# A change to a kernel

A Trainium2 kernel in Tile. Each change is traced through the code before it is run; then its result is given, and at the end why.

## The inputs

From the reference program:

~~~python
D_MODEL = 1024
BATCH = 1
SEQ = 512
DEPTH = 1
CHUNK = 64
Q_BLOCK = 128
EPS = 1e-6
FOX_HEADS = 4
FOX_DIM = 128
GDN_HEADS = 4
GDN_DK = 128
GDN_DV = 128
GDN_CONV = 4
SB_HEADS = 4
SB_DIM = 128
MEM_TOKENS = 256
MEM_HEADS = 4
MEM_DIM = 128
D_FF = 2816
FFN_CONV = 3
N_BRANCH = 3
FOX_W = FOX_HEADS * FOX_DIM
GDN_KW = GDN_HEADS * GDN_DK
GDN_VW = GDN_HEADS * GDN_DV
SB_W = SB_HEADS * SB_DIM
MEM_W = MEM_HEADS * MEM_DIM
IN_SPLITS = (
    FOX_W, FOX_W, FOX_W, FOX_HEADS,
    GDN_KW, GDN_KW, GDN_VW, GDN_HEADS, GDN_HEADS, GDN_VW,
    SB_W, SB_W, SB_W,
    N_BRANCH * D_MODEL,
)
N_IN = sum(IN_SPLITS)
kernel_name = "hybrid_fox_gdn_stickbreak_encoder"
~~~

The reference program's inputs, by name, type and shape:

~~~text
x: float32 [1, 512, 1024]
mem: float32 [1, 256, 1024]
norm_mix: float32 [1, 1024]
w_in: float32 [1, 1024, 8204]
fox_fbias: float32 [1, 4]
fox_qnorm: float32 [1, 128]
fox_knorm: float32 [1, 128]
gdn_conv: float32 [1, 4, 1536]
gdn_a_log: float32 [1, 4]
gdn_dt_bias: float32 [1, 4]
gdn_onorm: float32 [1, 128]
gate_bias: float32 [1, 3072]
w_oa: float32 [1, 512, 1024]
w_ob: float32 [1, 512, 1024]
w_oc: float32 [1, 512, 1024]
w_out: float32 [1, 1024, 1024]
norm_xq: float32 [1, 1024]
norm_mem: float32 [1, 1024]
w_mq: float32 [1, 1024, 512]
w_mkv: float32 [1, 1024, 1024]
mq_norm: float32 [1, 128]
mk_norm: float32 [1, 128]
w_mo: float32 [1, 512, 1024]
norm_ffn: float32 [1, 1024]
w_up: float32 [1, 1024, 5632]
ffn_conv: float32 [1, 3, 5632]
ffn_conv_b: float32 [1, 5632]
w_down: float32 [1, 2816, 1024]
~~~

## The kernel

This version passes the check below.

~~~python
import math
from contextlib import ExitStack
import numpy as np
import concourse.bass as bass
import concourse.tile as tile
from concourse import mybir
F32 = mybir.dt.float32
F32R = mybir.dt.float32r
BF16 = mybir.dt.bfloat16
AF = mybir.ActivationFunctionType
ALU = mybir.AluOpType
AX = mybir.AxisListType
P = 128
DB, MB, GB = 3, 3, 2
WB = (3, 2, 2)
DEFERRED = ("gk", "gq")
CROSS = "k0 q0 k1 q1 w0 k2 q2 w1 k3 q3 w2 w3 v"
ORDER = """K Q N V q R k v p0 F0 p1 F1 f0 S0 p2 S1 F2 p3 f1 e s0 S2 F3 z l f2 n0 n1 S3 n2 n3 n4 n5 f3 s1 s2
s3 n6 a0 a1 n7 c0 y0 y1 y2 y3 c1 b0 b1"""
D = 1024
T = 512
KC = D // P
M = 256
DFF = 2816
NF = DFF // P
H = 4
C = 64
EPS = 1e-6
NEG = -1e30
SCALE = P ** -0.5
COLS = {}
_n = 0
for _name, _w in (("norm_mix", 8), ("norm_mem", 8), ("norm_xq", 8), ("norm_ffn", 8),
                  ("fox_q", 1), ("fox_k", 1), ("mq", 1), ("mk", 1), ("onorm", 1),
                  ("gate_bias", 24), ("gdn_conv", 48), ("ffn_conv", 132), ("ffn_conv_b", 44),
                  ("row_bias", 1), ("row_alog", 1), ("row_sign", 1), ("eps", 1)):
    COLS[_name] = _n
    _n += _w
NCOLS = _n
CONST = {}
_n = 0
for _name, _w in (("ident", P), ("tri", P), ("mask_t", P), ("blk", 4), ("blk_low", 4), ("blk_up", 4)):
    CONST[_name] = (_n, _w)
    _n += _w
NCONST = _n
UNITS = {}
_n = 0
for _name, _w in (("gk", 4), ("gq", 4), ("rows", 1), ("gv", 4), ("f", 12), ("s", 12), ("gate0", 8), ("woa", 4),
                  ("gate2", 8), ("woc", 4), ("gz", 4), ("gate1", 8), ("wob", 4),
                  ("wout", 8), ("mq", 4), ("mk", 4), ("mv", 4), ("mo", 4), ("up", 44), ("down", 22)):
    UNITS[_name] = _n
    _n += _w
NUNITS = _n
def build(nc, tc, ctx, x_t, mem_t, w, cols_d, const_d, unit_d, out_t, dbg=None):
    cp = ctx.enter_context(tc.tile_pool(name="cp", bufs=1))
    wp = ctx.enter_context(tc.tile_pool(name="wp", bufs=3))
    sp = ctx.enter_context(tc.tile_pool(name="sp", bufs=2))
    pd = ctx.enter_context(tc.tile_pool(name="pd", bufs=DB, space=bass.MemoryType.PSUM))
    pm = ctx.enter_context(tc.tile_pool(name="pm", bufs=MB, space=bass.MemoryType.PSUM))
    pg = ctx.enter_context(tc.tile_pool(name="pg", bufs=GB, space=bass.MemoryType.PSUM))
    V, S, G, PE = nc.vector, nc.scalar, nc.gpsimd, nc.tensor
    pool = {}
    def tiles_of(which, tag, bufs, shape=(T,)):
        def alloc(name, dt=F32, n=None):
            return pool[which].tile([P, *(shape if n is None else (n,))], dt, tag=tag, name=name, bufs=bufs)
        return alloc
    work = tiles_of("work", "n", 4)
    awork = tiles_of("work", "w", 8)
    vwork = tiles_of("work", "v", 2)
    gwork = tiles_of("gdn", "gw", 7)
    gkeep = tiles_of("gdn", "gk", 18)
    atile = tiles_of("attn", "a", 16)
    hquad = tiles_of("h", "h", 4, (4, T))
    xquad = tiles_of("late", "xr", 2, (4, T))
    ztile = tiles_of("cross", "z", 18)
    nwork = tiles_of("cross", "zn", 12)
    zquad = tiles_of("cross", "zq", 4, (4, T))
    hidden = tiles_of("hidden", "hid", 2 * NF)
    ptile = tiles_of("pair", "p", 13)
    def dense_ps(name):
        return pd.tile([P, T], F32, tag="d", name=name)
    def misc_ps(name):
        return pm.tile([P, T], F32, tag="m", name=name)
    def gdn_ps(name):
        return pg.tile([P, T], F32, tag="g", name=name)
    def dump(name, ap):
        if dbg is not None and name in dbg:
            nc.sync.dma_start(dbg[name], ap)
    def exp_ln_tables():
        tc.keep_in_program_order(S.preload_act_table_set("natural_log_exp_and_others"))
    def in_one_go(after, tiles, func):
        with tc.issue_after(after.ins), tc.high_priority():
            for t in tiles:
                S.activation(t, t, func)
            exp_ln_tables()
    cols = cp.tile([P, NCOLS], F32, tag="cols", name="cols")
    const = cp.tile([P, NCONST], F32, tag="const", name="const")
    def col(name, i=0, lo=0, hi=P):
        return cols[lo:hi, COLS[name] + i:COLS[name] + i + 1]
    def cst(name):
        o, n = CONST[name]
        return const[:, o:o + n]
    eps = col("eps")
    gains = cols[:, COLS["fox_q"]:COLS["onorm"] + 1]
    ident = cst("ident")
    ones = cp.tile([P, P], F32, tag="ones", name="ones")
    ones_r = cp.tile([P, P], F32R, tag="ones_r", name="ones_r")
    units = {}
    def load_unit(u):
        raw = wp.tile([P, 1024], F32, tag="wraw", name=f"wraw{u}", bufs=WB[0])
        nc.sync.dma_start(raw, w[u])
        return raw
    def split_unit(u):
        raw = units.pop(u) if u in units else load_unit(u)
        hi = wp.tile([P, 1024], F32R, tag="whi", name=f"whi{u}", bufs=WB[1])
        lo = wp.tile([P, 1024], F32R, tag="wlo", name=f"wlo{u}", bufs=WB[2])
        S.activation(hi, raw, AF.Copy)
        V.tensor_tensor(lo, raw, hi.bitcast(F32), ALU.subtract)
        return hi, lo
    def split(src, alloc, name):
        hi = alloc(name + "h", F32R)
        lo = alloc(name + "l", F32R)
        S.activation(hi, src, AF.Copy)
        V.tensor_tensor(lo, src, hi.bitcast(F32), ALU.subtract)
        return hi, lo
    def split_scaled(src, hi, lo, g):
        S.activation(hi, src, AF.Copy, scale=g)
        V.scalar_tensor_tensor(lo, src, g, hi.bitcast(F32), ALU.mult, ALU.subtract)
        return hi, lo
    def mm3(ps, unit, blocks, xs, first, last):
        hi, lo = unit
        for i, (b, (xh, xl)) in enumerate(zip(blocks, xs)):
            PE.matmul(ps, hi[:, b], xh, start=first and i == 0, stop=False)
            PE.matmul(ps, hi[:, b], xl, start=False, stop=False)
        for i, (b, (xh, _)) in enumerate(zip(blocks, xs)):
            PE.matmul(ps, lo[:, b], xh, start=False, stop=last and i == len(xs) - 1)
    def block(i, n=P):
        return slice(i * P, i * P + n)
    def project(u, xs, name, n=T):
        ps = dense_ps(name)
        mm3(ps[:, :n], split_unit(u), [block(k) for k in range(KC)], xs, True, True)
        return ps
    def project_tokens(u, xs, name, nt):
        ps = [dense_ps(f"{name}{t}") for t in range(nt)]
        for g in range(4):
            hi, lo = split_unit(u + g)
            for t in range(nt):
                for q in range(2):
                    kc = 2 * g + q
                    s = slice(q * T, q * T + T)
                    b = slice(t * P, t * P + P)
                    xh, xl = xs[kc][0][:, b], xs[kc][1][:, b]
                    PE.matmul(ps[t], xh, hi[:, s], start=kc == 0, stop=False)
                    PE.matmul(ps[t], xh, lo[:, s], start=False, stop=False)
                    PE.matmul(ps[t], xl, hi[:, s], start=False, stop=kc == KC - 1)
        return ps
    def project_heads(u, ys, name, n=4):
        for g in range(n):
            unit = split_unit(u + g)
            for q in range(2):
                ps = dense_ps(f"{name}{2 * g + q}")
                mm3(ps, unit, [block(4 * q + k) for k in range(4)], ys, True, True)
                yield 2 * g + q, ps
    def rsqrt(ps, name, scale, n=T, work=work):
        a = work(name + "a", F32, n)
        b = work(name + "b", F32, n)
        S.activation(a, ps, AF.Ln, bias=eps, scale=scale)
        S.activation(a, a, AF.Exp, scale=-0.5)
        S.activation(b, a, AF.Square, scale=math.sqrt(scale))
        V.scalar_tensor_tensor(b, ps, EPS / scale, b, ALU.add, ALU.mult)
        V.scalar_tensor_tensor(a, b, -3.0, a, ALU.add, ALU.mult)
        return a
    def head_norm(src, name, scale, n=T, work=work, psum=misc_ps, light=False):
        sq = work(name + "s", F32, n)
        S.activation(sq, src, AF.Square)
        ps = psum(name + "p")
        if light:
            PE.matmul(ps[:, :n], ones, sq, start=True, stop=True)
        else:
            hi, lo = split(sq, lambda name, dt: work(name, dt, n), name)
            PE.matmul(ps[:, :n], ones_r, hi, start=True, stop=False)
            PE.matmul(ps[:, :n], ones_r, lo, start=False, stop=True)
        return rsqrt(ps[:, :n], name, scale, n, work)
    def sum_squares(tiles, name, eng, n=T):
        acc = work(name + "0", F32, n)
        S.activation(acc, tiles[0], AF.Square)
        for i, t in enumerate(tiles[1:]):
            sq = work(f"{name}{i + 1}", F32, n)
            S.activation(sq, t, AF.Square)
            eng.tensor_tensor(acc, acc, sq, ALU.add)
        return acc
    def load_mem(name, alloc):
        out = []
        for k in range(4):
            t = alloc(f"{name}{k}")
            nc.sync.dma_start(t, mem_t[:, k])
            out += [t[:, :M], t[:, M:]]
        return out
    def split_mem(tiles, name, alloc):
        out = []
        for k in range(0, KC, 2):
            hi = alloc(f"{name}h{k}", F32R)
            lo = alloc(f"{name}l{k}", F32R)
            for q in range(2):
                s = slice(q * M, q * M + M)
                out.append(split_scaled(tiles[k + q], hi[:, s], lo[:, s], col("norm_mem", k + q)))
        return out
    def open_pool(name, stack):
        pool[name] = stack.enter_context(tc.tile_pool(name=name, bufs=1))
    open_pool("h", ctx)
    open_pool("work", ctx)
    mixing = ExitStack()
    open_pool("attn", mixing)
    open_pool("pair", mixing)
    gdn_stage = ExitStack()
    open_pool("gdn", gdn_stage)
    nc.sync.dma_start(cols, cols_d)
    hs = []
    for k in range(KC):
        t = ptile(f"x{k}")
        nc.sync.dma_start(t, x_t[:, k])
        hs.append(t)
        if k in (0, 2, 5):
            u = UNITS["gk"] + len(units)
            units[u] = load_unit(u)
    nc.sync.dma_start(const, const_d)
    exp_ln_tables()
    V.tensor_scalar(gains, gains, -0.5, None, ALU.mult)
    G.memset(ones, 1.0)
    V.tensor_copy(ones_r, ones)
    xs, acc = [], None
    for k in range(KC):
        sq = work(f"xsq{k}")
        S.activation(sq, hs[k], AF.Square)
        xs.append(split_scaled(hs[k], gkeep(f"xh{k}", F32R), gkeep(f"xl{k}", F32R), col("norm_mix", k)))
        if acc is not None:
            V.tensor_tensor(sq, sq, acc, ALU.add)
        acc = sq
    ps = misc_ps("xps")
    PE.matmul(ps, ones, acc, start=True, stop=True)
    r_x = cp.tile([P, T], F32, tag="rh", name="r_x")
    V.tensor_scalar(r_x, rsqrt(ps, "rx", 1.0 / D), -0.5, None, ALU.mult)
    gl = cp.tile([P, H, 8], F32, tag="gl", name="gl")
    egl = cp.tile([P, H, 8], F32, tag="egl", name="egl")
    ident_b = cp.tile([P, P], BF16, tag="identb", name="identb")
    V.tensor_copy(ident_b, ident)
    mkt = cp.tile([P, P], BF16, tag="mkt", name="mkt")
    V.tensor_copy(mkt, cst("mask_t"))
    mkt2 = mkt[:, None, :].to_broadcast([P, 4, P])
    def v4(t):
        return t.rearrange("p (a b) -> p a b", a=4)
    def normalize():
        for k in range(KC):
            if k % 4 == 0:
                two = hquad(f"hh{k // 4}", F32R), hquad(f"hl{k // 4}", F32R)
            hi, lo = two[0][:, k % 4], two[1][:, k % 4]
            t = hs[k]
            V.scalar_tensor_tensor(t, t, col("norm_mix", k), r_x, ALU.mult, ALU.mult)
            S.activation(hi, t, AF.Copy)
            V.tensor_tensor(lo, t, hi.bitcast(F32), ALU.subtract)
            hs[k] = hi, lo
    conv = {}
    raws = {}
    def project_conv(g):
        raws[g] = []
        for h in range(H):
            u = UNITS[g] + h
            t = atile(f"{g}u{h}")
            if g in DEFERRED:
                V.tensor_tensor(t, project(u, xs, f"{g}{h}"), r_x, ALU.mult)
            else:
                S.activation(t, project(u, hs, f"{g}{h}"), AF.Copy)
            raws[g].append(t)
    def convolve(g, base):
        conv[g] = cs = [ptile(f"{g}{h}") for h in range(H)]
        for h in range(H):
            t, c, w = raws[g][h], conv[g][h], 4 * (base + h)
            last = S.activation(c, t, AF.Copy, scale=col("gdn_conv", w + 3))
            for i in (1, 2, 3):
                V.scalar_tensor_tensor(c[:, i:], t[:, :T - i], col("gdn_conv", w + 3 - i), c[:, i:], ALU.mult, ALU.add)
        in_one_go(last, cs, AF.Silu)
    R = 96
    rh = rl = None
    rc = cp.tile([P, 4, 3, H], F32, tag="rcol", name="rcol")
    ngc = cp.tile([P, 4, H], F32, tag="ngc", name="ngc")
    beta = cp.tile([P, 4, H], F32, tag="beta", name="beta")
    bege = cp.tile([P, 4, H], F32, tag="bege", name="bege")
    tail = cp.tile([P, 4, H], F32, tag="tail", name="tail")
    def scalars():
        nonlocal rh, rl
        ps = dense_ps("rows")
        mm3(ps[:R, :], split_unit(UNITS["rows"]), [block(k, R) for k in range(KC)], hs, True, True)
        u1 = work("rows_u")
        u2 = work("rows_e")
        msk = work("rows_m")
        ncoef = cp.tile([P, 1], F32, tag="ncoef", name="ncoef")
        G.memset(msk[0:32], 1.0)
        G.memset(msk[32:64], 0.0)
        G.memset(msk[64:96], 1.0)
        G.memset(msk[64:96, 0::C], 0.0)
        V.tensor_scalar(u1[:R], ps[:R, :], col("row_bias", 0, 0, R), col("row_sign", 0, 0, R), ALU.add, ALU.mult)
        S.activation(u2[:R], u1[:R], AF.Abs)
        S.activation(u2[:R], u2[:R], AF.Exp, scale=-1.0)
        S.activation(u2[:R], u2[:R], AF.Ln, bias=1.0)
        V.scalar_tensor_tensor(u1[:R], u1[:R], 0.0, u2[:R], ALU.max, ALU.add)
        S.activation(ncoef[:R], col("row_alog", 0, 0, R), AF.Exp)
        V.tensor_scalar(u1[:R], u1[:R], ncoef[:R], -1.0, ALU.mult, ALU.mult)
        rows = work("rows")
        V.tensor_tensor_scan(rows[:R], msk[:R], u1[:R], 0.0, ALU.mult, ALU.add)
        dump("rows", rows[:R])
        rh = cp.tile([P, T], F32R, tag="rh", name="rh")
        rl = cp.tile([P, T], F32R, tag="rl", name="rl")
        S.activation(rh[:R], rows[:R], AF.Copy)
        V.tensor_tensor(rl[:R], rows[:R], rh[:R].bitcast(F32), ALU.subtract)
        ps = misc_ps("rcol")
        for t in range(4):
            PE.transpose(ps[:, t * R:t * R + R], rows[:R, t * P:t * P + P], ident[:R, :R])
        V.tensor_copy(rc, ps[:, :4 * R].rearrange("p (a b c) -> p a b c", a=4, b=3)[:, :, :, :H])
        V.tensor_scalar(ngc, rc[:, :, 2], -1.0, None, ALU.mult)
        S.activation(beta, rc[:, :, 1], AF.Exp)
        V.tensor_tensor(bege, rc[:, :, 1], rc[:, :, 2], ALU.add)
        S.activation(bege, bege, AF.Exp)
    def select(ps, kind, h, stop=True):
        sel = sp.tile([P, P], F32R, tag="sel", name=f"sel_{kind}{h}")
        def unit(r):
            return ident[:R, r:r + 1].to_broadcast([R, P])
        if kind == "-c":
            V.tensor_scalar(sel[:R], unit(h), -1.0, None, ALU.mult)
        else:
            V.tensor_copy(sel[:R], unit(64 + h))
        PE.matmul(ps, sel[:R], rh[:R], start=True, stop=False)
        PE.matmul(ps, sel[:R], rl[:R], start=False, stop=stop)
    def blocks(name):
        return gwork(name).rearrange("p (a b) -> p a b", a=16)
    comp = blocks("comp")
    comp_low = blocks("comp_low")
    G.memset(comp_low, 0.0)
    atts = [gkeep(f"att{i}") for i in range(2)]
    prep = []
    def prep_head(h):
        cq, ck, cv = (conv[g][h] for g in ("gq", "gk", "gv"))
        rk = head_norm(ck, f"gkn{h}", 1.0, work=gwork, psum=gdn_ps, light=True)
        V.scalar_tensor_tensor(ck, ck, -0.5, rk, ALU.mult, ALU.mult)
        rq = head_norm(cq, f"gqn{h}", 1.0, work=gwork, psum=gdn_ps, light=True)
        V.scalar_tensor_tensor(cq, cq, -0.5 * SCALE, rq, ALU.mult, ALU.mult)
        q, k = cq, ck
        pt = gdn_ps(f"pt{h}")
        select(pt, "g", h)
        qg = gkeep(f"qg{h}")
        S.activation(qg, pt, AF.Exp)
        V.tensor_copy(gl[:, h, :], pt[:, C - 1::C])
        PE.matmul(v4(pt), ident_b, mkt2, start=False, stop=True, skip_group_check=True)
        et = gwork(f"et{h}")
        for t in range(4):
            s = slice(t * P, t * P + P)
            S.activation(et[:, s], pt[:, s], AF.Exp, bias=ngc[:, t, h:h + 1])
        S.activation(egl[:, h, :], gl[:, h, :], AF.Exp)
        for f in range(2):
            b = slice(f * C, f * C + C)
            V.tensor_tensor(tail[b, :, h], gl[b, h, f::2], rc[b, :, 2, h], ALU.subtract)
        S.activation(tail[:, :, h], tail[:, :, h], AF.Exp)
        pk = gdn_ps(f"pk{h}")
        pq = gdn_ps(f"pq{h}")
        for t in range(4):
            s = slice(t * P, t * P + P)
            PE.matmul(pk[:, s], k[:, s], k[:, s], start=True, stop=True)
            PE.matmul(pq[:, s], k[:, s], q[:, s], start=True, stop=True)
        hh = slice(4 * h, 4 * h + 4)
        for m in range(4):
            b = slice(m * 32, m * 32 + 32)
            V.tensor_tensor(comp[b, hh, :], v4(pk)[b, :, b], v4(et)[b, :, b], ALU.mult)
            if m % 2 == 0:
                c = slice(m * 32 + 32, m * 32 + 64)
                V.tensor_tensor(comp_low[b, hh, :], v4(pk)[b, :, c], v4(et)[b, :, c], ALU.mult)
        att = atts[h // 2][:, h % 2 * 256:h % 2 * 256 + 256].rearrange("p (a b) -> p a b", a=4)
        for f in range(2):
            b = slice(f * C, f * C + C)
            V.tensor_tensor(att[b], v4(pq)[b, :, b], v4(et)[b, :, b], ALU.mult)
        pkt = gdn_ps(f"pkt{h}")
        pvt = gdn_ps(f"pvt{h}")
        kb = gkeep(f"kb{h}")
        kt = gkeep(f"kt{h}")
        vb = gkeep(f"vb{h}")
        for t in range(4):
            s = slice(t * P, t * P + P)
            PE.transpose(pkt[:, s], k[:, s], ident)
            PE.transpose(pvt[:, s], cv[:, s], ident)
        for dst, src, c in ((kb, pkt, bege), (kt, pkt, tail), (vb, pvt, beta)):
            V.tensor_tensor(v4(dst), v4(src), c[:, :, h:h + 1].to_broadcast([P, 4, P]), ALU.mult)
        V.tensor_tensor(qg, q, qg, ALU.mult)
        prep.append((kb, kt, vb, qg, att))
    inverse = []
    bup = cp.tile([P, 4, H, 4], F32, tag="bup", name="bup")
    def eliminate():
        low = [ptile(f"low{f}").rearrange("p (j i) -> p j i", j=32) for f in range(2)]
        inv = gwork("inv")
        nc.scalar.dma_start(inv, unit_d)
        inv = inv.rearrange("p (i c) -> p i c", i=32)
        for f in range(2):
            s = slice(16 * f, 16 * f + 16)
            V.transpose(low[f].rearrange("p j i -> p i j"),
                        comp[:, :, None, s].to_broadcast([P, 16, 2, 16]).rearrange("p h c i -> p i h c"))
        bl = cp.tile([P, 32], F32, tag="bl", name="bl")
        V.transpose(bl, beta.rearrange("p t h -> p h t")[:, :, :, None].to_broadcast([P, H, 4, 2]))
        for f in range(2):
            V.tensor_tensor(low[f], low[f], bl[:, None, 16 * f:16 * f + 16].to_broadcast([P, 32, 16]), ALU.mult)
        V.tensor_tensor(bup, beta[:, :, :, None].to_broadcast([P, 4, H, 4]),
                        cst("blk_up")[:, None, None, :].to_broadcast([P, 4, H, 4]), ALU.mult)
        for j in range(31):
            n, m = 31 - j, j // 2 + 1
            t = gwork(f"tmp{j}")[:, :n * m].rearrange("p (a b) -> p a b", a=n)
            for f in range(2):
                a, b = max(j + 1, 16 * f), 16 * f + 16
                if a < b:
                    V.tensor_tensor(t[:, a - j - 1:b - j - 1], low[f][:, j, a - 16 * f:, None].to_broadcast([P, b - a, m]),
                                    inv[:, j, None, :m].to_broadcast([P, b - a, m]), ALU.mult)
            V.tensor_tensor(inv[:, j + 1:, :m], inv[:, j + 1:, :m], t, ALU.subtract)
        xcomp = blocks("xcomp")
        ycomp = blocks("ycomp")
        inverse[:] = xcomp, ycomp
        V.transpose(xcomp.rearrange("p h (c e) -> p c h e", e=2), inv.rearrange("p i c -> p c i"))
        V.transpose(ycomp, xcomp)
    def expand(dst, src, blk, h):
        G.tensor_tensor(dst.rearrange("p (t m c) -> p t m c", t=4, m=4),
                        src[:, 4 * h:4 * h + 4, None, :].to_broadcast([P, 4, 4, 32]),
                        cst(blk)[:, None, :, None].to_broadcast([P, 4, 4, 32]), ALU.mult)
    gdn = []
    def last_level():
        xcomp, ycomp = inverse
        bts, ys = [], []
        for h in range(H):
            bts.append(gwork(f"bt{h}"))
            expand(bts[h], comp_low, "blk_low", h)
        ps = gdn_ps("t1p")
        for h in range(H):
            for t in range(4):
                o = (4 * h + t) * 32
                PE.matmul(ps[:, o:o + 32], bts[h][:, t * P:t * P + P], xcomp[:, 4 * h + t], start=True, stop=True)
        for h in range(H):
            ys.append(gwork(f"y{h}"))
            expand(ys[h], ycomp, "blk", h)
            V.tensor_tensor(bts[h].rearrange("p (t m c) -> p t m c", t=4, m=4),
                            ps[:, h * P:h * P + P].rearrange("p (t c) -> p t c", t=4)[:, :, None, :].to_broadcast([P, 4, 4, 32]),
                            bup[:, :, h, :, None].to_broadcast([P, 4, 4, 32]), ALU.mult)
        ps = gdn_ps("yp")
        for h in range(H):
            for t in range(4):
                o = (4 * h + t) * 32
                PE.matmul(ps[:, o:o + 32], bts[h][:, t * P:t * P + P], ycomp[:, 4 * h + t], start=True, stop=True)
        for h in range(H):
            for m in (0, 2):
                b = slice(m * 32, m * 32 + 32)
                S.activation(v4(ys[h])[b, :, m * 32 + 32:m * 32 + 64],
                             ps[b, h * P:h * P + P].rearrange("p (t c) -> p t c", t=4), AF.Copy, scale=-1.0)
        for h in range(H):
            kb, kt, vb, qg, att = prep[h]
            y = ys[h]
            dump(f"y{h}", y)
            pu = gdn_ps(f"pu{h}")
            pw = gdn_ps(f"pw{h}")
            for t in range(4):
                s = slice(t * P, t * P + P)
                PE.matmul(pu[:, s], y[:, s], vb[:, s], start=True, stop=True)
                PE.matmul(pw[:, s], kb[:, s], y[:, s], start=True, stop=True)
            S.activation(vb, pu, AF.Copy)
            S.activation(kb, pw, AF.Copy)
            gdn.append((vb, kb, qg, att, kt))
    st = [None] * H
    def scan(n):
        t, f = divmod(n, 2)
        b = slice(f * C, f * C + C)
        s = slice(t * P, t * P + P)
        cc = slice(n * C, n * C + C)
        sts = gwork(f"st{n}")
        vns = gwork(f"vn{n}")
        for h in range(H):
            u, wt, qg, att, kt = gdn[h]
            ps = gdn_ps(f"sc{n}{h}")
            if n:
                vn = vns[:, h * P:h * P + P]
                PE.matmul(ps[b, :P], wt[:, cc], st[h], start=True, stop=True)
                V.tensor_tensor(vn[b], u[b, s], ps[b, :P], ALU.subtract)
                vnb = vn[b]
                PE.matmul(ps[:, 256:256 + C], st[h], qg[:, cc], start=True, stop=False)
            else:
                vnb = u[b, s]
            PE.matmul(ps[:, 256:256 + C], vnb, att[b, t], start=n == 0, stop=True)
            S.activation(qg[:, cc], ps[:, 256:256 + C], AF.Copy)
            if n < 7:
                PE.matmul(ps[:, P:2 * P], kt[b, s], vnb, start=True, stop=True)
                s2 = sts[:, h * P:h * P + P]
                if n:
                    V.scalar_tensor_tensor(s2, st[h], egl[:, h, n:n + 1], ps[:, P:2 * P], ALU.mult, ALU.add)
                else:
                    V.tensor_copy(s2, ps[:, P:2 * P])
                st[h] = s2
    def qkv_head(u, h, name, norm, alloc):
        out = alloc(h)
        for which in range(2):
            ps = project(u + 3 * h + which, hs, f"{name}{which}{h}")
            t = out[which]
            if norm is None:
                S.activation(t, ps, AF.Copy, scale=1.0 if which else SCALE)
            else:
                S.activation(t, ps, AF.Copy)
                r = head_norm(t, f"{name}n{which}{h}", 1.0 / P)
                V.scalar_tensor_tensor(t, t, col(norm[which]), r, ALU.mult, ALU.mult)
        ps = project(u + 3 * h + 2, hs, f"{name}v{h}")
        t = vwork(f"{name}vt{h}")
        S.activation(t, ps, AF.Copy)
        ps = misc_ps(f"{name}vp{h}")
        for j in range(4):
            s = slice(j * P, j * P + P)
            PE.transpose(ps[:, s], t[:, s], ident)
        S.activation(out[2], ps, AF.Copy)
        return out
    def packed(name, kinds):
        out, half = [], None
        for i, dt in enumerate(kinds):
            a, c = awork(f"{name}{i}0", dt), awork(f"{name}{i}2", dt)
            if half is None or half[0] != dt:
                t = awork(f"{name}{i}1", dt)
                b, half = t[:, :256], (dt, t[:, 256:])
            else:
                b, half = half[1], None
            out.append([a[:, 384:], b, a[:, :384], c])
        return out
    ya = []
    fox = [None] * H
    def fox_head(h):
        fq, fk, fv = fox[h]
        pc = misc_ps(f"fc{h}")
        select(pc, "-c", h)
        dms, pts = packed(f"fd{h}", (F32, F32))
        for i, dm in enumerate(dms):
            S.activation(dm, pc[:, :P * (i + 1)], AF.Identity, bias=rc[:, i, 0, h:h + 1])
            G.affine_select(dm[:, i * P:], dm[:, i * P:], [[-1, P]], ALU.is_ge, NEG, base=0, channel_multiplier=1)
        out = misc_ps(f"fo{h}")
        for i, dm in enumerate(dms):
            n = P * (i + 1)
            q = slice(i * P, i * P + P)
            ps = misc_ps(f"fs{h}{i}")
            PE.matmul(ps[:, :n], fq[:, q], fk[:, :n], start=True, stop=True)
            V.scalar_tensor_tensor(dm, ps[:, :n], SCALE, dm, ALU.mult, ALU.add)
            mx = sp.tile([P, 2], F32, tag="mx", name=f"fm{h}{i}", bufs=4)
            V.tensor_reduce(mx[:, 0:1], dm, AX.X, ALU.max, negate=True)
            S.activation(dm, dm, AF.Exp, bias=mx[:, 0:1], accum_out=mx[:, 1:2])
            V.reciprocal(mx[:, 1:2], mx[:, 1:2])
            V.tensor_scalar(dm, dm, mx[:, 1:2], None, ALU.mult)
            ps = misc_ps(f"fT{h}{i}")
            for j in range(i + 1):
                s = slice(j * P, j * P + P)
                PE.transpose(ps[:, s], dm[:, s], ident)
            pt = pts[i]
            if i % 2:
                S.activation(pt, ps[:, :n], AF.Copy)
            else:
                V.tensor_copy(pt, ps[:, :n])
            for j in range(i + 1):
                PE.matmul(out[:, q], fv[:, j * P:j * P + P], pt[:, j * P:j * P + P], start=j == 0, stop=j == i)
        ya.append(split(out, atile, f"ya{h}"))
    def fox_tiles(h):
        return [atile(f"f{i}{h}") for i in range(3)]
    def fox_qkv(h):
        fox[h] = qkv_head(UNITS["f"], h, "f", ("fox_q", "fox_k"), fox_tiles)
    mixed = []
    def mix(b, wo, ys, halves=(0, 1)):
        for half in halves:
            gate = [ptile(f"gate{b}{half}{i}") for i in range(4)]
            for i in range(4):
                m = 4 * half + i
                ps = project(UNITS[f"gate{b}"] + m, hs, f"g{b}{m}")
                last = S.activation(gate[i], ps, AF.Identity, bias=col("gate_bias", 8 * b + m))
            in_one_go(last, gate, AF.Sigmoid)
            for i, ps in project_heads(UNITS[wo] + 2 * half, ys, f"{wo}{half}", 2):
                m = 4 * half + i
                V.tensor_tensor(gate[i], gate[i], ps, ALU.mult)
                if len(mixed) < KC:
                    mixed.append(gate[i])
                else:
                    V.tensor_tensor(mixed[m], mixed[m], gate[i], ALU.add)
    tri_r = cp.tile([P, 2, P], F32R, tag="tri_r", name="tri_r")
    V.tensor_copy(tri_r[:, 0], cst("tri"))
    V.tensor_scalar(tri_r[:, 1], ones, -1.0, None, ALU.mult)
    yc = []
    stick = [None] * H
    def stick_head(h):
        sq, sk, sv = stick[h]
        e_t, h_t, a_t = (t[::-1] for t in packed(f"s{h}", (F32R, F32R, F32)))
        later = []
        for j in range(3, -1, -1):
            n = T - j * P
            ps = misc_ps(f"sz{h}{j}")[:, :n]
            PE.matmul(ps, sk[:, j * P:j * P + P], sq[:, j * P:], start=True, stop=True)
            e, eh, ef = e_t[j], h_t[j], a_t[j]
            S.activation(ef, ps, AF.Abs)
            S.activation(ef, ef, AF.Exp, scale=-1.0)
            S.activation(ef, ef, AF.Ln, bias=1.0)
            V.scalar_tensor_tensor(ef, ps, 0.0, ef, ALU.max, ALU.add)
            G.affine_select(ef[:, :P], ef[:, :P], [[1, P]], ALU.is_gt, 0.0, base=0, channel_multiplier=-1)
            S.activation(eh, ef, AF.Copy)
            V.tensor_tensor(e, ef, eh.bitcast(F32), ALU.subtract)
            PE.matmul(ps, tri_r[:, 0], eh, start=False, stop=False, skip_group_check=True)
            PE.matmul(ps, tri_r[:, 0], e, start=False, stop=not later, skip_group_check=True)
            for i, (o, lh, ll) in enumerate(later):
                o -= j * P
                PE.matmul(ps[:, o:], tri_r[:, 1], lh, start=False, stop=False, skip_group_check=True)
                PE.matmul(ps[:, o:], tri_r[:, 1], ll, start=False, stop=i == len(later) - 1, skip_group_check=True)
            later.append((j * P, eh, e))
            aj = a_t[j]
            S.activation(aj, ps, AF.Exp)
            G.affine_select(aj[:, :P], aj[:, :P], [[1, P]], ALU.is_gt, 0.0, base=0, channel_multiplier=-1)
        ps = misc_ps(f"so{h}")
        for j in range(4):
            s = slice(j * P, j * P + P)
            PE.matmul(ps[:, j * P:], sv[:, s], a_t[j], start=j == 0, stop=j == 3)
        yc.append(split(ps, atile, f"yc{h}"))
    def stick_tiles(h):
        return [ptile(f"s{i}{h}") for i in range(3)]
    def stick_qkv(h):
        stick[h] = qkv_head(UNITS["s"], h, "s", None, stick_tiles)
    sz, yb = [], []
    def silu_gate():
        sz.extend(atile(f"sz{h}") for h in range(H))
        for h in range(H):
            ps = project(UNITS["gz"] + h, hs, f"gz{h}")
            last = S.activation(sz[h], ps, AF.Copy)
        in_one_go(last, sz, AF.Silu)
    def delta_out(h):
        o = gdn[h][2]
        dump(f"oT{h}", o)
        r = head_norm(o, f"on{h}", 1.0 / P)
        V.tensor_tensor(r, r, sz[h], ALU.mult)
        y = vwork(f"yb{h}")
        V.scalar_tensor_tensor(y, o, col("onorm"), r, ALU.mult, ALU.mult)
        yb.append(split(y, atile, f"yb{h}"))
    for step in ORDER.split():
        step, h = step[0], int(step[1:] or 0)
        {"p": prep_head, "F": fox_qkv, "f": fox_head, "S": stick_qkv, "s": stick_head, "n": scan,
         "e": lambda h: eliminate(), "l": lambda h: last_level(),
         "K": lambda h: project_conv("gk"), "Q": lambda h: project_conv("gq"), "V": lambda h: project_conv("gv"),
         "k": lambda h: convolve("gk", 4), "q": lambda h: convolve("gq", 0), "v": lambda h: convolve("gv", 8),
         "N": lambda h: normalize(), "R": lambda h: scalars(), "z": lambda h: silu_gate(),
         "a": lambda h: mix(0, "woa", ya, (h,)), "c": lambda h: mix(2, "woc", yc, (h,)),
         "y": delta_out, "b": lambda h: mix(1, "wob", yb, (h,))}[step](h)
    gdn_stage.close()
    ms = []
    for m in range(KC):
        dump(f"mixed{m}", mixed[m])
        if m % 4 == 0:
            hi4, lo4 = hquad(f"msh{m}", F32R), hquad(f"msl{m}", F32R)
        hi, lo = hi4[:, m % 4], lo4[:, m % 4]
        S.activation(hi, mixed[m], AF.Copy)
        V.tensor_tensor(lo, mixed[m], hi.bitcast(F32), ALU.subtract)
        ms.append((hi, lo))
    mixing.close()
    open_pool("late", ctx)
    cross = ExitStack()
    open_pool("cross", cross)
    xr = []
    for i in range(2):
        t = xquad(f"xr{i}")
        nc.sync.dma_start(t, x_t[:, 4 * i:4 * i + 4])
        xr += [t[:, m] for m in range(4)]
    mem_sb = load_mem("mem_sb", ztile)
    quad = []
    def residual(ps, x_in, m, name, gain, acc, alloc):
        V.tensor_tensor(x_in, ps, x_in, ALU.add)
        sq = work(f"{name}s{m}")
        S.activation(sq, x_in, AF.Square)
        if acc is not None:
            V.tensor_tensor(sq, sq, acc, ALU.add)
        if m % 4 == 0:
            quad[:] = [alloc(f"{name}h{m}", F32R), alloc(f"{name}l{m}", F32R)]
        return split_scaled(x_in, quad[0][:, m % 4], quad[1][:, m % 4], col(gain, m)), sq
    xs_mem = split_mem(mem_sb, "mem", ztile)
    acc = sum_squares(mem_sb, "memq", V, M)
    ps = misc_ps("memps")
    PE.matmul(ps[:, :M], ones, acc, start=True, stop=True)
    for t in range(2):
        PE.matmul(ps[:, M + t:M + t + 1], acc[:, t * P:t * P + P], ones[:, 0:1], start=True, stop=True)
    r_mem = ztile("r_mem")
    V.tensor_scalar(r_mem[:, :M + 2], rsqrt(ps[:, :M + 2], "rmem", 1.0 / D, M + 2), -0.5, None, ALU.mult)
    acc = None
    xq = []
    for m in range(KC):
        ps = project(UNITS["wout"] + m, ms, f"wo{m}")
        s, acc = residual(ps, xr[m], m, "xq", "norm_xq", acc, zquad)
        dump(f"x2{m}", xr[m])
        xq.append(s)
    x2 = xr
    ps = misc_ps("xqps")
    PE.matmul(ps, ones, acc, start=True, stop=True)
    r_xq = cp.tile([P, T], F32, tag="rh", name="r_xq")
    V.tensor_scalar(r_xq, rsqrt(ps, "rxq", 1.0 / D), -0.5, None, ALU.mult)
    def memory_key(h):
        ps = project(UNITS["mk"] + h, xs_mem, f"mk{h}", M)
        if h % 2 == 0:
            mem_k.append(ztile(f"memk{h}"))
        kn = mem_k[h // 2][:, h % 2 * M:h % 2 * M + M]
        V.tensor_tensor(kn, ps[:, :M], r_mem[:, :M], ALU.mult)
        r = head_norm(kn, f"mkn{h}", 1.0 / P, M, work=nwork, light=True)
        V.scalar_tensor_tensor(kn, kn, col("mk"), r, ALU.mult, ALU.mult)
    def memory_query(h):
        ps = project(UNITS["mq"] + h, xq, f"mq{h}")
        q = ztile(f"mqT{h}")
        V.tensor_tensor(q, ps, r_xq, ALU.mult)
        r = head_norm(q, f"mqn{h}", 1.0 / P, work=nwork, light=True)
        V.scalar_tensor_tensor(q, q, col("mq"), r, ALU.mult, ALU.mult)
        qs.append(q)
    def memory_weights(h):
        halves = []
        k = mem_k[h // 2][:, h % 2 * M:h % 2 * M + M]
        for g in range(2):
            ps = misc_ps(f"msc{h}{g}").rearrange("p (a b) -> p a b", a=2)
            p = nwork(f"mp{h}{g}").rearrange("p (a b) -> p a b", a=2)
            mx = sp.tile([P, 4], F32, tag="mx", name=f"mm{h}{g}", bufs=4)
            for i in range(2):
                PE.matmul(ps[:, i], qs[h][:, (2 * g + i) * P:(2 * g + i) * P + P], k, start=True, stop=True)
            V.tensor_reduce(mx[:, 0:2], ps, AX.X, ALU.max)
            V.tensor_scalar(mx[:, 0:2], mx[:, 0:2], -SCALE, None, ALU.mult)
            for i in range(2):
                S.activation(p[:, i], ps[:, i], AF.Exp, bias=mx[:, i:i + 1], scale=SCALE, accum_out=mx[:, 2 + i:3 + i])
            V.reciprocal(mx[:, 2:4], mx[:, 2:4])
            for i in range(2):
                V.tensor_scalar(p[:, i], p[:, i], mx[:, 2 + i:3 + i], None, ALU.mult)
            ps = gdn_ps(f"mT{h}{g}").rearrange("p (a b) -> p a b", a=2)
            for i in range(2):
                for j in range(2):
                    PE.transpose(ps[:, j, i * P:i * P + P], p[:, i, j * P:j * P + P], ident)
            pt = awork(f"mpt{h}{g}")
            S.activation(pt, ps.rearrange("p a b -> p (a b)"), AF.Copy)
            halves.append(pt)
        pts.append(halves)
    def memory_values():
        for t, ps in enumerate(project_tokens(UNITS["mv"], xs_mem, "mv", 2)):
            v = vwork(f"memv{t}")
            S.activation(v, ps, AF.Copy, scale=r_mem[:, M + t:M + t + 1])
            mem_v.append(v)
    mem_k, mem_v, qs, pts = [], [], [], []
    for step in CROSS.split():
        {"k": memory_key, "q": memory_query, "w": memory_weights, "v": lambda h: memory_values()}[step[0]](int(step[1:] or 0))
    ym = []
    for h in range(H):
        ps = dense_ps(f"mo{h}")
        for g in range(2):
            for j in range(2):
                PE.matmul(ps[:, g * 256:g * 256 + 256], mem_v[j][:, h * P:h * P + P], pts[h][g][:, j * 256:j * 256 + 256],
                          start=j == 0, stop=j == 1)
        ym.append(split(ps, ztile, f"ym{h}"))
    acc = None
    x3, xf = x2, []
    for m, ps in project_heads(UNITS["mo"], ym, "wmo"):
        s, acc = residual(ps, x2[m], m, "xf", "norm_ffn", acc, hquad)
        dump(f"x3{m}", x3[m])
        xf.append(s)
    ps = misc_ps("xfps")
    PE.matmul(ps, ones, acc, start=True, stop=True)
    r_f = cp.tile([P, T], F32, tag="rl", name="r_f")
    V.tensor_scalar(r_f, rsqrt(ps, "rf", 1.0 / D), -0.5, None, ALU.mult)
    cross.close()
    open_pool("hidden", ctx)
    hid = []
    for m in range(NF):
        ab = []
        for z in range(2):
            j = m + NF * z
            ps = project(UNITS["up"] + 2 * m + z, xf, f"up{j}")
            u = awork(f"u{j}")
            V.tensor_tensor(u, ps, r_f, ALU.mult)
            c = awork(f"uc{j}")
            S.activation(c, u, AF.Identity, bias=col("ffn_conv_b", j), scale=col("ffn_conv", 3 * j + 2))
            for s in (1, 2):
                V.scalar_tensor_tensor(c[:, s:], u[:, :T - s], col("ffn_conv", 3 * j + 2 - s), c[:, s:], ALU.mult, ALU.add)
            ab.append(c)
        S.activation(ab[0], ab[0], AF.Silu)
        V.tensor_tensor(ab[1], ab[0], ab[1], ALU.mult)
        hid.append(split(ab[1], hidden, f"hid{m}"))
    unit = None
    for m in range(KC):
        ps = dense_ps(f"dn{m}")
        k = 0
        while k < NF:
            c = m * NF + k
            if c % 8 == 0:
                unit = split_unit(UNITS["down"] + c // 8)
            n = min(8 - c % 8, NF - k)
            mm3(ps, unit, [block(c % 8 + i) for i in range(n)], hid[k:k + n], k == 0, k + n == NF)
            k += n
        o = awork(f"out{m}")
        V.tensor_tensor(o, ps, x3[m], ALU.add)
        nc.sync.dma_start(out_t[m], o)
def constants():
    i = np.arange(P)
    c = np.zeros((P, NCONST), np.float32)
    def put(name, a):
        o = CONST[name][0]
        c[:, o:o + P] = a
    put("ident", np.eye(P))
    put("tri", np.where(i[:, None] >= i[None, :], -1.0, 0.0))
    same = i[:, None] // C == i[None, :] // C
    put("mask_t", np.where(same & (i[None, :] >= i[:, None]), 0.0, NEG))
    o = CONST["blk"][0]
    c[:, o:o + 4] = i[:, None] // 32 == np.arange(4)[None, :]
    o = CONST["blk_low"][0]
    c[:, o:o + 4] = (i[:, None] // 32 + 1 == np.arange(4)[None, :]) & (i[:, None] // 32 % 2 == 0)
    o = CONST["blk_up"][0]
    c[:, o:o + 4] = (i[:, None] // 32 == 1 + np.arange(4)[None, :]) & (i[:, None] // 32 % 2 == 1)
    return c
def unit_columns():
    i = np.arange(P)
    return (np.arange(32)[None, :, None] == 2 * np.arange(16)[None, None, :] + (i % 2)[:, None, None]).reshape(P, T).astype(np.float32)
def layout(inputs):
    f = np.float32
    g = {k: np.asarray(v) for k, v in inputs.items()}
    def tiles(a, n):
        k, m = a.shape
        t = a.reshape(k // P, P, m // P, P).transpose(2, 0, 1, 3).reshape(-1, 8, P, P)
        t = t.transpose(0, 2, 1, 3).reshape(-1, P, 1024)
        assert t.shape[0] == n, t.shape
        return t
    def tokens(a):
        return a.reshape(4, 2, P, 512).transpose(0, 2, 1, 3).reshape(4, P, 1024)
    def by_head(a):
        return tiles(a, 12).reshape(3, H, P, 1024).transpose(1, 0, 2, 3).reshape(12, P, 1024)
    wi = g["w_in"][0]
    w = np.empty((NUNITS, P, 1024), f)
    def put(name, t):
        w[UNITS[name]:UNITS[name] + t.shape[0]] = t
    put("mk", tiles(g["w_mkv"][0][:, :512], 4))
    put("mv", tokens(g["w_mkv"][0][:, 512:]))
    put("gq", tiles(wi[:, 1540:2052], 4))
    put("gk", tiles(wi[:, 2052:2564], 4))
    put("gv", tiles(wi[:, 2564:3076], 4))
    put("gz", tiles(wi[:, 3084:3596], 4))
    put("f", by_head(wi[:, :1536]))
    put("s", by_head(wi[:, 3596:5132]))
    for b in range(3):
        put(f"gate{b}", tiles(wi[:, 5132 + 1024 * b:5132 + 1024 * (b + 1)], 8))
    put("woa", tiles(g["w_oa"][0], 4))
    put("wob", tiles(g["w_ob"][0], 4))
    put("woc", tiles(g["w_oc"][0], 4))
    put("wout", tiles(g["w_out"][0], 8))
    put("mq", tiles(g["w_mq"][0], 4))
    put("mo", tiles(g["w_mo"][0], 4))
    up = tiles(g["w_up"][0], 44)
    put("up", up.reshape(2, NF, P, 1024).transpose(1, 0, 2, 3).reshape(44, P, 1024))
    put("down", tiles(g["w_down"][0], 22))
    ws = np.zeros((P, KC, P), f)
    for r, c in ((0, 1536), (32, 3076), (64, 3080)):
        ws[:, :, r:r + 4] = wi[:, c:c + 4].reshape(KC, P, 4).transpose(1, 0, 2)
    put("rows", ws.reshape(1, P, 1024))
    cols = np.zeros((P, NCOLS), f)
    def pc(name, a):
        a = a.reshape(-1, P).T
        cols[:, COLS[name]:COLS[name] + a.shape[1]] = a
    for n in ("norm_mix", "norm_mem", "norm_xq", "norm_ffn", "gate_bias", "ffn_conv_b"):
        pc(n, g[n][0])
    pc("fox_q", g["fox_qnorm"][0])
    pc("fox_k", g["fox_knorm"][0])
    pc("mq", g["mq_norm"][0])
    pc("mk", g["mk_norm"][0])
    pc("onorm", g["gdn_onorm"][0])
    pc("gdn_conv", g["gdn_conv"][0].reshape(4, 12, P).transpose(1, 0, 2))
    pc("ffn_conv", g["ffn_conv"][0].reshape(3, 44, P).transpose(1, 0, 2))
    o = COLS["row_bias"]
    cols[0:4, o] = g["fox_fbias"][0]
    cols[64:68, o] = g["gdn_dt_bias"][0]
    cols[64:68, COLS["row_alog"]] = g["gdn_a_log"][0]
    o = COLS["row_sign"]
    cols[0:64, o] = -1.0
    cols[64:96, o] = 1.0
    cols[:, COLS["eps"]] = EPS
    x_t = np.ascontiguousarray(g["x"][0].T.reshape(KC, P, T).transpose(1, 0, 2))
    mem_t = np.ascontiguousarray(g["mem"][0].T.reshape(4, 2, P, M).transpose(2, 0, 1, 3).reshape(P, 4, T))
    return {"x_t": x_t, "mem_t": mem_t, "w": w, "cols": cols, "const": constants(), "unit": unit_columns()}
def kernel(**inputs):
    import concourse.bacc as bacc
    from concourse.bass_utils import run_bass_kernel_spmd
    arrays = layout(inputs)
    nc = bacc.Bacc("TRN2", target_bir_lowering=False, num_devices=1)
    args = [nc.dram_tensor(n, a.shape, F32, kind="ExternalInput").ap() for n, a in arrays.items()]
    out = nc.dram_tensor("out", (KC, P, T), F32, kind="ExternalOutput").ap()
    with tile.TileContext(nc, schedule_with_timeline_sim=True) as tc, ExitStack() as ctx:
        build(nc, tc, ctx, *args, out)
    r = run_bass_kernel_spmd(nc, [arrays], core_ids=[0])
    o = np.asarray(r.results[0]["out"]).reshape(D, T)
    return np.ascontiguousarray(o.T)[None]
~~~

## The check

Each version is built for the chip and then run in the instruction-level simulator with its race detector on. The run must end, and the outputs must be finite and agree with the reference within bounds. A version can fail by a data race, a semaphore race, a deadlock, NaN or inf, wrong values, a read of memory that it has not written, or a refusal by the build. The simulator fills memory that was never written with NaN and refuses most reads of bytes that still belong to an earlier tile. Tile gives a tile its slot at its first write; tiles of one tag take their slots in the order in which the code first writes them, while other ready work may be reordered; a deadlock over slots is found when the kernel is built.

## Change 1, to the kernel above

~~~diff
--- before.py
+++ after.py
@@ -13,10 +13,12 @@
 P = 128
 DB, MB, GB = 3, 3, 2
 WB = (3, 2, 2)
+FYP = (8, 11, 14)
+GW = 7
 DEFERRED = ("gk", "gq")
 CROSS = "k0 q0 k1 q1 w0 k2 q2 w1 k3 q3 w2 w3 v"
-ORDER = """K Q N V q R k v p0 F0 p1 F1 f0 S0 p2 S1 F2 p3 f1 e s0 S2 F3 z l f2 n0 n1 S3 n2 n3 n4 n5 f3 s1 s2
-s3 n6 a0 a1 n7 c0 y0 y1 y2 y3 c1 b0 b1"""
+ORDER = """K Q q N V k v R p0 F0 f0 F1 p1 S0 p2 F2 p3 S1 f1 F3 f2 e l n0 S2 z n1 s0 n2 n3 n4 S3 n5 f3 s1 n6
+s2 n7 s3 y0 a0 y1 y2 a1 c0 y3 c1 b0 b1"""
 D = 1024
 T = 512
 KC = D // P
@@ -67,16 +69,17 @@
     work = tiles_of("work", "n", 4)
     awork = tiles_of("work", "w", 8)
     vwork = tiles_of("work", "v", 2)
-    gwork = tiles_of("gdn", "gw", 7)
-    gkeep = tiles_of("gdn", "gk", 18)
-    atile = tiles_of("attn", "a", 16)
+    gwork = tiles_of("gdn", "gw", GW)
+    gkeep = tiles_of("gdn", "gk", 14)
+    ftile = tiles_of("attn", "f", FYP[0])
+    ytile = tiles_of("attn", "y", FYP[1])
     hquad = tiles_of("h", "h", 4, (4, T))
     xquad = tiles_of("late", "xr", 2, (4, T))
     ztile = tiles_of("cross", "z", 18)
     nwork = tiles_of("cross", "zn", 12)
     zquad = tiles_of("cross", "zq", 4, (4, T))
     hidden = tiles_of("hidden", "hid", 2 * NF)
-    ptile = tiles_of("pair", "p", 13)
+    ptile = tiles_of("pair", "p", FYP[2])
     def dense_ps(name):
         return pd.tile([P, T], F32, tag="d", name=name)
     def misc_ps(name):
@@ -231,8 +234,9 @@
     xs, acc = [], None
     for k in range(KC):
         sq = work(f"xsq{k}")
+        xtile = gkeep if k < KC - 1 else ftile
         S.activation(sq, hs[k], AF.Square)
-        xs.append(split_scaled(hs[k], gkeep(f"xh{k}", F32R), gkeep(f"xl{k}", F32R), col("norm_mix", k)))
+        xs.append(split_scaled(hs[k], xtile(f"xh{k}", F32R), xtile(f"xl{k}", F32R), col("norm_mix", k)))
         if acc is not None:
             V.tensor_tensor(sq, sq, acc, ALU.add)
         acc = sq
@@ -265,7 +269,7 @@
         raws[g] = []
         for h in range(H):
             u = UNITS[g] + h
-            t = atile(f"{g}u{h}")
+            t = ytile(f"{g}u{h}")
             if g in DEFERRED:
                 V.tensor_tensor(t, project(u, xs, f"{g}{h}"), r_x, ALU.mult)
             else:
@@ -337,6 +341,8 @@
     G.memset(comp_low, 0.0)
     atts = [gkeep(f"att{i}") for i in range(2)]
     prep = []
+    def by_token(dst, src, c, h):
+        V.tensor_tensor(v4(dst), v4(src), c[:, :, h:h + 1].to_broadcast([P, 4, P]), ALU.mult)
     def prep_head(h):
         cq, ck, cv = (conv[g][h] for g in ("gq", "gk", "gv"))
         rk = head_norm(ck, f"gkn{h}", 1.0, work=gwork, psum=gdn_ps, light=True)
@@ -378,17 +384,16 @@
             V.tensor_tensor(att[b], v4(pq)[b, :, b], v4(et)[b, :, b], ALU.mult)
         pkt = gdn_ps(f"pkt{h}")
         pvt = gdn_ps(f"pvt{h}")
-        kb = gkeep(f"kb{h}")
         kt = gkeep(f"kt{h}")
         vb = gkeep(f"vb{h}")
         for t in range(4):
             s = slice(t * P, t * P + P)
             PE.transpose(pkt[:, s], k[:, s], ident)
             PE.transpose(pvt[:, s], cv[:, s], ident)
-        for dst, src, c in ((kb, pkt, bege), (kt, pkt, tail), (vb, pvt, beta)):
-            V.tensor_tensor(v4(dst), v4(src), c[:, :, h:h + 1].to_broadcast([P, 4, P]), ALU.mult)
+        S.activation(kt, pkt, AF.Copy)
+        by_token(vb, pvt, beta, h)
         V.tensor_tensor(qg, q, qg, ALU.mult)
-        prep.append((kb, kt, vb, qg, att))
+        prep.append((kt, vb, qg, att))
     inverse = []
     bup = cp.tile([P, 4, H, 4], F32, tag="bup", name="bup")
     def eliminate():
@@ -453,7 +458,7 @@
                 S.activation(v4(ys[h])[b, :, m * 32 + 32:m * 32 + 64],
                              ps[b, h * P:h * P + P].rearrange("p (t c) -> p t c", t=4), AF.Copy, scale=-1.0)
         for h in range(H):
-            kb, kt, vb, qg, att = prep[h]
+            kt, vb, qg, att = prep[h]
             y = ys[h]
             dump(f"y{h}", y)
             pu = gdn_ps(f"pu{h}")
@@ -461,10 +466,15 @@
             for t in range(4):
                 s = slice(t * P, t * P + P)
                 PE.matmul(pu[:, s], y[:, s], vb[:, s], start=True, stop=True)
-                PE.matmul(pw[:, s], kb[:, s], y[:, s], start=True, stop=True)
+            by_token(y, y, bege, h)
+            for t in range(4):
+                s = slice(t * P, t * P + P)
+                PE.matmul(pw[:, s], kt[:, s], y[:, s], start=True, stop=True)
+            wt = gwork(f"wt{h}")
             S.activation(vb, pu, AF.Copy)
-            S.activation(kb, pw, AF.Copy)
-            gdn.append((vb, kb, qg, att, kt))
+            S.activation(wt, pw, AF.Copy)
+            by_token(kt, kt, tail, h)
+            gdn.append((vb, wt, qg, att, kt))
     st = [None] * H
     def scan(n):
         t, f = divmod(n, 2)
@@ -558,9 +568,9 @@
                 V.tensor_copy(pt, ps[:, :n])
             for j in range(i + 1):
                 PE.matmul(out[:, q], fv[:, j * P:j * P + P], pt[:, j * P:j * P + P], start=j == 0, stop=j == i)
-        ya.append(split(out, atile, f"ya{h}"))
+        ya.append(split(out, ytile, f"ya{h}"))
     def fox_tiles(h):
-        return [atile(f"f{i}{h}") for i in range(3)]
+        return [ftile(f"f{i}{h}") for i in range(3)]
     def fox_qkv(h):
         fox[h] = qkv_head(UNITS["f"], h, "f", ("fox_q", "fox_k"), fox_tiles)
     mixed = []
@@ -614,14 +624,14 @@
         for j in range(4):
             s = slice(j * P, j * P + P)
             PE.matmul(ps[:, j * P:], sv[:, s], a_t[j], start=j == 0, stop=j == 3)
-        yc.append(split(ps, atile, f"yc{h}"))
+        yc.append(split(ps, ytile, f"yc{h}"))
     def stick_tiles(h):
         return [ptile(f"s{i}{h}") for i in range(3)]
     def stick_qkv(h):
         stick[h] = qkv_head(UNITS["s"], h, "s", None, stick_tiles)
     sz, yb = [], []
     def silu_gate():
-        sz.extend(atile(f"sz{h}") for h in range(H))
+        sz.extend(ftile(f"sz{h}") for h in range(H))
         for h in range(H):
             ps = project(UNITS["gz"] + h, hs, f"gz{h}")
             last = S.activation(sz[h], ps, AF.Copy)
@@ -633,7 +643,7 @@
         V.tensor_tensor(r, r, sz[h], ALU.mult)
         y = vwork(f"yb{h}")
         V.scalar_tensor_tensor(y, o, col("onorm"), r, ALU.mult, ALU.mult)
-        yb.append(split(y, atile, f"yb{h}"))
+        yb.append(split(y, ytile, f"yb{h}"))
     for step in ORDER.split():
         step, h = step[0], int(step[1:] or 0)
         {"p": prep_head, "F": fox_qkv, "f": fox_head, "S": stick_qkv, "s": stick_head, "n": scan,
~~~

### Trace

1. The diff in order.
 - Constants: `FYP = (8, 11, 14)`, `GW = 7`, new `ORDER`.
 - Pools: tag `gk` goes from 18 to 14. Tag `a` (16) is split into `f` (8) and `y` (11). Tag `p` goes from 13 to 14; `gw` stays 7.
 - `xh7`, `xl7` move to tag `f`.
 - Conv raws, `ya`, `yc`, `yb` use `y`; fox tiles and `sz` use `f`.
 - `by_token` is new. `prep_head` drops `kb` and copies `kt` unscaled.
 - `last_level` scales `y` by `bege`, adds four `wt` tiles in `gw`, and scales `kt` by `tail` afterwards.

2. Space. Before: gk 18 + a 16 + p 13 + gw 7 = 54 tiles. After: 14 + 8 + 11 + 14 + 7 = 54 tiles of the same [128, 512] fp32 size. No growth. PSUM pools are unchanged.

3. Names. Do any `atile` or `kb` uses survive? The seven `atile` uses (raws, ya, fox tiles, yc, sz, yb and the definition) are all replaced. `prep` holds `(kt, vb, qg, att)` and is unpacked as such. `gdn` holds `(vb, wt, qg, att, kt)`, matching `u, wt, qg, att, kt` in `scan`, and `gdn[h][2]` is still `qg`. Closed.

4. Step order, which Python itself must survive. K and Q read `xs`; V follows N, so `hs` holds pairs. `q` needs only Q's raws. R precedes p0 and f0, which read `rc` and `rh`. Each F precedes its f, each S its s; e, l, n0 follow p3. z and n7 precede y0, f3 precedes a0, s3 precedes c0, y3 precedes b0. a0 and a1 fill the eight `mixed` entries before c0. `r_x` shares tag `rh` with the later `rh` tile, and its last reader, N, is before R.

5. Algebra. Before, pw[d,c] = sum over p of k[p,d]·bege[p]·y[p,c]. Now `by_token(y, y, bege, h)` multiplies row p of block t by `bege[p,t,h]`, and `PE.matmul(pw[:, s], kt[:, s], y[:, s]...)` contracts over the same p. Equal up to rounding. Does `pu` see the scaled y? Its four matmuls are traced before the scaling, so the in-place write is a WAR dependency on them. `by_token(kt, kt, tail, h)` likewise follows the pw matmuls, and `scan` reads kt after it. `tail` and `bege` sit in `cp`, with `tail[:, :, h]` last written in `prep_head`.

6. Operand legality. `S.activation(kt, pkt, AF.Copy)` reads PSUM and writes SBUF fp32. The new `by_token` calls on y and kt have both inputs in SBUF at partition 0, so the different-quadrant hazard named in the Trainium skill's VectorE page does not arise. Input and output are the same elements in the same order, and a two-tensor op has no 2-port mode that splits the range. Closed.

7. Tag `gk`, 14 slots. xh0..6 and xl0..6 take 14. K and Q release them. Then att0, att1 and qg, kt, vb for four heads: 2 + 12 = 14, exactly full. The release needs only K and Q, which need no later gk tile.

8. Tag `f`, 8 slots. xh7, xl7 (2), F0 (5), F1 (8). F2 takes the two x slots and one of f0's, f0 being earlier. F3 comes after f1: two f0 slots plus f1's. z comes after f2: 3 for F3 + 4 for sz = 7. Fits.

9. Tag `p`, 14 slots. x0..7 (8) + gq conv (12). gk conv takes the last two, then x slots that N releases; N needs no gk conv tile. Conv total is 12. S0 comes after p1: 6 + 3 = 9. S1 comes after p3; e adds two `low` tiles: 8. S2 brings 9 once low is gone. a0 + a1 hold 8; with S2 and S3 still held that is 14.

10. Tag `gw`, 7 slots, with wt new. In `last_level`: comp_low, xcomp, ycomp, bt0..3 = 7. y0 and y1 take comp_low's and xcomp's slots after the first expands and the t1p matmuls. y2 and y3 take bt0's and bt1's after their yp matmuls, which need no y. Then y0..3 = 4; wt0 is the fifth, wt1 the sixth at most, and each y_h goes free after pw_h. wt0..3 remain for the whole scan, leaving 3.
 - n0: vn0 is never written; st0 takes 1.
 - n1: vn1, st1: all 3 in use.
 - n2: vn2 needs st0 or vn1; both are released when n1's four heads finish, and n1 already has st1. Then st2 takes the other.
 - n6 repeats this; n7 writes only vn7. Three slots suffice, with no cycle.

11. Tag `y`, 11 slots. Raws: K 4, Q 4, V 3, and gv3 waits for a gq raw freed by step q, which is independent of V. Later order: ya0, ya1, ya2 (6), yc0 (8), ya3 (10), yc1h (11). yc1l must wait, and every ya is read by both a0 and a1, later in the code. Is this a deadlock?

12. Follow it. s1's last matmuls finish before the split, so stick1 and its awork are free; `so1` stays in an `m` bank because `lo` reads it. s2 completes and holds `so2`; s3 runs its sz tiles through the third bank, then `so3` takes it. y0's `on0p` waits for `m`, holding `n` tiles. What do a0 and a1 need? Gates in `p` (step 9), dense PSUM, the weight tags, `ya`. y0, y1, y2 use none of `p`, `d` or weights, and s1..s3 use no dense bank. So a0 and a1 can overtake as ready work.

13. Could `keep_in_program_order` on the table preload in a0 tie it behind the stuck Scalar copy `yc2h`? The old counts test that: ya 8 + sz 4 + yc0, yc1 4 = 16, so `S.activation(hi...)` of yc2 already waited for a1, and a0's and a1's preloads had to pass it. That version passes, so this ordering does not bind to slot-stalled work. The newly overtaken y0..y2 contain no preload of their own.

14. After a1, 8 slots return: yc1l, yc2 (2), yc3 (2), yb0 (2), yb1h. yb1l waits for yc, released by c1. c0 and c1 need `p` (mixed 8 + 4, with the c0 gates freed by their adds) and dense banks. Stalled y1..y3 hold `v`, `n` and perhaps `m`, but no `p` slot and no dense bank. c1 completes, yb1..yb3 follow, then b0 and b1. No cycle.

15. Weighing. The riskiest places are the 11-slot `y` tag, closed by `mix` using no `m`, `n` or `v` tile, and the three `gw` slots left to the scan, closed by n0 writing no vn and n1 freeing two. Scaling order is kept by tracked dependencies. No fault was found; the remaining doubt is the scheduler's handling of the deeper stall. The forecast is a pass.

Verdict before the run: it passes the check (chance of passing: 86 in 100).

### Result

The version passed the check.

## Why change 1 passed

A near version deadlocked:

~~~text
DeadlockException: Deadlock detected!
Tile gate203_3776 (needed by I-3904, InstActivation from kernel.py::575) is waiting for a slot of tag 'p' of pool 'pair' (bufs=11); all of that tag's slots are held by gate000_3337, gate001_3338, gate002_3339, gate003_3340, gate010_3542, gate011_3543, gate012_3544, gate013_3545, gate200_3773, gate201_3774, gate202_3775.
Tile woc02_3952 (needed by I-3953, InstMatmult from kernel.py::135) is waiting for a slot of tag 'd' of pool 'pd' (bufs=3); all of that tag's slots are held by g23_3873, woc00_3916, woc01_3931.
[cut]
~~~

From that version to this one (the hunks that bear on the fault; 7 others are left out):

~~~diff
--- before.py
+++ after.py
@@ -14,9 +14,10 @@
 DB, MB, GB = 3, 3, 2
 WB = (3, 2, 2)
-FYP = (6, 12, 11)
+FYP = (8, 11, 14)
+GW = 7
 DEFERRED = ("gk", "gq")
 CROSS = "k0 q0 k1 q1 w0 k2 q2 w1 k3 q3 w2 w3 v"
-ORDER = """K Q N V q R k v p0 F0 p1 F1 f0 S0 p2 S1 F2 p3 f1 e s0 S2 F3 z l f2 n0 n1 S3 n2 n3 n4 n5 f3 s1 s2
-s3 n6 a0 a1 n7 c0 y0 y1 y2 y3 c1 b0 b1"""
+ORDER = """K Q q N V k v R p0 F0 f0 F1 p1 S0 p2 F2 p3 S1 f1 F3 f2 e l n0 S2 z n1 s0 n2 n3 n4 S3 n5 f3 s1 n6
+s2 n7 s3 y0 a0 y1 y2 a1 c0 y3 c1 b0 b1"""
 D = 1024
 T = 512
~~~

The gate tag `p` is the tight place. `mixed` keeps the first eight gates from a0 and a1 alive. Each later `mix` call then allocates four more with `gate = [ptile(f"gate{b}{half}{i}") for i in range(4)]`.

None of those four can be given back early. `in_one_go(last, gate, AF.Sigmoid)` issues the sigmoids behind `last`, the fourth gate's activation, and only the multiply and the add into `mixed` after them end a gate's use. So c0 needs 8 + 4 = 12 slots at once, a rule that follows from the code.

The near version had `FYP = (6, 12, 11)`. Its message shows exactly that shortage: eight gate00x/gate01x tiles plus gate200 to gate202 hold all 11 slots, and gate203 waits. The bank of g23 then cannot be read out. woc00 and woc01 hold the other two `d` banks, because their multiplies need the sigmoids, so woc02 waits as well.

`FYP = (8, 11, 14)` gives 14 slots, two above that need. 14 also covers eight gates beside S2 and S3. The kernel before the change had 13. The new `ORDER` still puts c0 after a0 and a1, so the slot count is what removes this cycle.

The smaller `y` tag holds because `mix` uses dense banks and no `m`, `n` or `v` tile, so a0 and a1 can free the `ya` tiles while later splits wait.

On a chip. No chip run of this version is shown, and a pass in the simulator leaves that open.

The trace in hindsight. Steps 9 and 14 come nearest to deciding it: step 9 counts 14 for the gates beside S2 and S3, and step 14 has "mixed 8 + 4". Neither says why four fresh gates must coexist, which is the sigmoid batch behind `last`, nor sets 12 against 14.

Step 13 is false: "yc2 already waited for a1". Tag `a` was indeed full at 8 + 4 + 4 = 16, but `sz` sat in it too. y0 could free sz0 without a1, since so2 and so3 left a third `m` bank. The old pass therefore does not prove that the a0 and a1 preloads get past a stalled yc2h, and that argument was a guess.

The pass settles the doubt about the deeper `y` stall and the three `gw` slots left to the scan.

To carry over. When a pool tag that carries both long-lived results and a batch is resized, add the results kept alive to the whole batch if its first release waits for its last member's write, and follow the PSUM banks held by that batch.
